# A change to a kernel

A Trainium2 kernel in Tile. Each change is traced through the code before it is run; then its result is given, and at the end why.

## The inputs

From the reference program:

~~~python
D_MODEL = 2048
BATCH = 1
SEQ = 1024
DEPTH = 1
GRID_W = 64
CTX_LEN = 256
N_MIXERS = 2
N_HEADS = 16
HEAD_DIM = D_MODEL // N_HEADS
NA_MAX_ROWS = 8
NA_COLS = 16
CONV_WIDTH = 3
N_EXPERTS = 16
EC_FACTOR = 2
D_FF_EXPERT = D_MODEL // 2
N_MOD = 6
RMS_EPS = 1e-6
NEG_INF = -1e30
N_CONV_LAYERS = (DEPTH + N_MIXERS - 1) // N_MIXERS
N_NA_LAYERS = DEPTH // N_MIXERS
kernel_name = "hybrid_shortconv_natten_ecmoe_dit"
_drawn_inputs = setup_inputs
def setup_inputs(seed: int = 0) -> dict:
    key = jax.random.key(seed)
    ks = jax.random.split(key, 20)
    D, F, E = D_MODEL, D_FF_EXPERT, N_EXPERTS
    nrm = jax.random.normal
    return {
        'x': nrm(ks[0], (BATCH, SEQ, D), jnp.float32),
        'c': nrm(ks[1], (BATCH, D), jnp.float32),
        'ctx': nrm(ks[2], (BATCH, CTX_LEN, D), jnp.float32),
        'c_ctx': nrm(ks[3], (D,), jnp.float32),
        'w_ada': nrm(ks[4], (DEPTH, D, N_MOD * D), jnp.float32) * (0.5 * D ** -0.5),
        'b_ada': nrm(ks[5], (DEPTH, N_MOD * D), jnp.float32) * 0.01,
        'norm_g': 1.0 + 0.02 * nrm(ks[6], (DEPTH, 2, D), jnp.float32),
        'conv_w_in': nrm(ks[7], (N_CONV_LAYERS, D, 3 * D), jnp.float32) * D ** -0.5,
        'conv_w': nrm(ks[8], (N_CONV_LAYERS, CONV_WIDTH, D), jnp.float32) * CONV_WIDTH ** -0.5,
        'conv_w_out': nrm(ks[9], (N_CONV_LAYERS, D, D), jnp.float32) * D ** -0.5,
        'attn_w_qkv': nrm(ks[10], (N_NA_LAYERS, D, 3 * D), jnp.float32) * D ** -0.5,
        'attn_w_out': nrm(ks[11], (N_NA_LAYERS, D, D), jnp.float32) * D ** -0.5,
        'attn_rpb': 0.1 * nrm(ks[12], (N_NA_LAYERS, N_HEADS, 2 * NA_MAX_ROWS - 1, 2 * NA_COLS - 1), jnp.float32),
        'w_router': nrm(ks[13], (DEPTH, D, E), jnp.float32) * D ** -0.5,
        'w1': nrm(ks[14], (DEPTH, E, D, F), jnp.float32) * D ** -0.5,
        'w3': nrm(ks[15], (DEPTH, E, D, F), jnp.float32) * D ** -0.5,
        'w2': nrm(ks[16], (DEPTH, E, F, D), jnp.float32) * F ** -0.5,
        'final_g': 1.0 + 0.02 * nrm(ks[17], (D,), jnp.float32),
    }
def setup_inputs(seed=0):
    import zlib
    import numpy as np
    out = dict(_drawn_inputs(seed))
    spreads = {}
    factors = {'b_ada': 3.645, 'norm_g': 3.933, 'final_g': 2.823}
    for name, (base, spread) in spreads.items():
        noise = np.random.default_rng([zlib.crc32(name.encode()), seed]).standard_normal(out[name].shape)
        drawn = base * np.exp(spread * noise) if base else spread * noise
        out[name] = __import__('jax').numpy.asarray(drawn.astype(out[name].dtype))
    for name, factor in factors.items():
        out[name] = (out[name] * factor).astype(out[name].dtype)
    return out
~~~

## The kernel

This version passes the check below. Parts that the changes do not touch are left out, as marked.

~~~python
from contextlib import ExitStack
import concourse.bass as bass
import concourse.tile as tile
from concourse import mybir
from concourse._compat import with_exitstack
F32 = mybir.dt.float32
F32R = mybir.dt.float32r
BF16 = mybir.dt.bfloat16
I32 = mybir.dt.int32
AF = mybir.ActivationFunctionType
OP = mybir.AluOpType
AX = mybir.AxisListType
P = 128
N = 1024
D = 2048
E = 16
F = 1024
CAP = 128
NC_ = N // P
KD = D // P
KF = F // P
EPS = 1e-6
NSLOT = 41
def dram(t, offset, *dims):
    return bass.AP(tensor=t.tensor, offset=t.offset + offset, ap=[list(d) for d in dims])
@with_exitstack
def hybrid_layer(ctx: ExitStack, tc: tile.TileContext, x, c, w_ada, b_ada, norm_g, w_in, w_conv, w_out,
# ... lines 28 to 31 left out
    consts = ctx.enter_context(tc.tile_pool(name="consts", bufs=1))
    slots = ctx.enter_context(tc.tile_pool(name="slots", bufs=NSLOT))
    scratch = ctx.enter_context(tc.tile_pool(name="scratch", bufs=1, space=bass.MemoryType.DRAM))
    psum = ctx.enter_context(tc.tile_pool(name="psum", bufs=2, space=bass.MemoryType.PSUM))
    ctx.enter_context(tc.manual_schedule())
    def slot(dtype=F32, name="s"):
        return slots.tile([P, 1024], dtype, name=name, tag="s")
    def acc_bank():
        return psum.tile([P, 512], F32, name="acc", tag="acc", bufs=6)
    def tr_bank():
        return psum.tile([P, 512], F32, name="tr", tag="tr", bufs=2)
    mm = nc.tensor.matmul
    def v3(t, b=128):
        return t.rearrange("p (a b) -> p a b", b=b)
    def split(raw, hi=None, lo=None):
        hi = slot(F32R, "hi") if hi is None else hi
        lo = slot(F32R, "lo") if lo is None else lo
        nc.scalar.copy(hi, raw)
        nc.vector.tensor_sub(lo, raw, hi.bitcast(F32))
        return hi, lo
    def rsqrt(y, v, t):
        nc.scalar.activation(y, v, AF.Sqrt)
        nc.vector.reciprocal(y, y)
        nc.vector.tensor_mul(t, y, y)
        nc.vector.tensor_mul(t, t, v)
        nc.vector.tensor_scalar(t, t, -0.5, 1.5, op0=OP.mult, op1=OP.add)
        nc.vector.tensor_mul(y, y, t)
    ident = consts.tile([P, P], F32, name="ident")
    iot = consts.tile([P, P], F32, name="iot")
    nc.gpsimd.iota(iot, pattern=[[1, P]], base=0, channel_multiplier=-1, allow_small_or_imprecise_dtypes=True)
    nc.vector.tensor_scalar(ident, iot, 0.0, None, op0=OP.is_equal)
    before = consts.tile([P, P], BF16, name="before")
    nc.vector.tensor_scalar(before, iot, 0.0, None, op0=OP.is_gt)
    ones_b = consts.tile([P, P], BF16, name="ones_b")
    nc.vector.memset(ones_b, 1.0)
    ones = consts.tile([P, 1], F32, name="ones")
# ... lines 68 to 72 left out
    rows = slot(name="rows")[:, :P]
    nc.scalar.dma_start(rows[0:16], dram(c, 0, [P, 16], [1, P]))
    nc.scalar.dma_start(rows[16:48], dram(norm_g, 0, [P, 32], [1, P]))
    nc.scalar.dma_start(rows[48:96], dram(w_conv, 0, [P, 48], [1, P]))
    nc.scalar.dma_start(rows[96:128], dram(b_ada, 0, [P, 32], [1, P]))
    xcol = []
    for j in range(KD):
        t = slot(name="xcol")
        nc.sync.dma_start(v3(t), dram(x, j * P, [D, P], [P * D, NC_], [1, P]))
        xcol.append(t)
    wr = consts.tile([P, KD, E], F32, name="wr")
    nc.scalar.dma_start(wr, dram(w_router, 0, [E, P], [P * E, KD], [1, E]))
    ps = tr_bank()
    nc.tensor.transpose(ps[:, :P], rows, ident)
    cols = consts.tile([P, P], F32, name="cols")
    nc.vector.tensor_copy(cols, ps[:, :P])
    silu_c = consts.tile([P, KD], F32, name="silu_c")
    nc.scalar.activation(silu_c, cols[:, 0:16], AF.Silu)
    ng1, ng2 = cols[:, 16:32], cols[:, 32:48]
    ba1 = cols[:, 96:112]
    nc.vector.tensor_scalar(cols[:, 112:128], cols[:, 112:128], 1.0, None, op0=OP.add)
    ba2 = cols[:, 112:128]
    def wc(i, j):
        return cols[:, 48 + 16 * i + j:49 + 16 * i + j]
    G1 = consts.tile([P, KD], F32, name="G1")
    S1 = consts.tile([P, KD], F32, name="S1")
    G2 = consts.tile([P, KD], F32, name="G2")
# ... lines 100 to 116 stand in the diff
        col = (2, 1, 0)[part] * D + j * P
# ... lines 118 to 125 stand in the diff
        t = slot(name="xT")
        for b in range(2):
            ps = tr_bank()
            for i in range(4):
                nc.tensor.transpose(ps[:, i * P:(i + 1) * P], xcol[j][:, (4 * b + i) * P:(4 * b + i + 1) * P], ident)
# ... lines 131 to 137 stand in the diff
        nc.vector.tensor_reduce(ss[:, j], v3(sq), axis=AX.X, op=OP.add)
        xcol[j] = None
    st = consts.tile([P, 3, NC_], F32, name="st")
    nc.vector.tensor_reduce(st[:, 0], ss.rearrange("p j c -> p c j"), axis=AX.X, op=OP.add)
    nc.vector.tensor_scalar(st[:, 1], st[:, 0], 1.0 / D, EPS, op0=OP.mult, op1=OP.add)
    rsqrt(st[:, 0], st[:, 1], st[:, 2])
    rrow = slot(name="rrow")
    for b in range(2):
        ps = tr_bank()
        for i in range(4):
            nc.tensor.transpose(ps[:, i * P:(i + 1) * P],
                                st[:, 0, 4 * b + i:4 * b + i + 1].to_broadcast([P, P]), ident)
        nc.scalar.copy(rrow[:, b * 512:(b + 1) * 512], ps)
    for j in range(KD):
        nc.gpsimd.tensor_tensor(xT_t[j], xT_t[j], rrow, op=OP.mult)
    raws, whl = {}, {}
    hhi, hlo = [None] * KD, [None] * KD
    def win_split(h):
        whl[h] = split(raws.pop(h))
    def conv_in_mm(banks, h, k8, first, last):
# ... lines 158 to 160 left out
        for i, (w, hh) in enumerate(((ws, hhi[k]), (ws, hlo[k]), (wl, hhi[k]))):
            for b in range(2):
                mm(banks[b], w, hh[:, b * 512:(b + 1) * 512], start=first and i == 0, stop=last and i == 2)
    banks = {n: [acc_bank(), acc_bank()] for n in range(3)}
    def conv_k(k):
        for n in range(3):
            conv_in_mm(banks[n], 2 * n + k // 8, k % 8, k == 0, k == KD - 1)
    def ada1_dve(i):
        g, q = divmod(i, 4)
        acc = ada1_acc[g]
        for kk in range(3):
            k = 4 * q + kk
            for m in range(2):
                w = v3(ada1_raw[i][m], 256)[:, kk]
                if k == 0:
                    nc.vector.tensor_scalar(acc[:, m], w, silu_c[:, k:k + 1], None, op0=OP.mult)
                else:
                    nc.vector.scalar_tensor_tensor(acc[:, m], w, silu_c[:, k:k + 1], acc[:, m],
                                                   op0=OP.mult, op1=OP.add)
    ada1_ps = {}
    def ada1_pe(i):
        g, q = divmod(i, 4)
        if q == 0:
            ada1_ps[g] = tr_bank()
        ps = ada1_ps[g]
        k = 4 * q + 3
        for m in range(2):
            w = v3(ada1_raw[i][m], 256)[:, 3]
            for b in range(2):
                mm(ps[:, 2 * m + b:2 * m + b + 1], w[:, b * P:(b + 1) * P], silu_c[:, k:k + 1],
                   start=q == 0 and m == 0 and b == 0, stop=False, skip_group_check=True)
    def hT(j):
        th = slot(name="hT")
        hi, lo = slot(F32R, "hi"), slot(F32R, "lo")
        nc.scalar.activation(hi, xT_t[j], AF.Identity, bias=S1[:, j:j + 1], scale=G1[:, j:j + 1])
        nc.scalar.activation(th, xT_t[j], AF.Identity, bias=S1[:, j:j + 1], scale=G1[:, j:j + 1])
        xT_t[j] = None
        hhi[j], hlo[j] = hi, lo
        return lambda: nc.vector.tensor_sub(lo, th, hi.bitcast(F32))
# ... lines 200 to 213 stand in the diff
                    win_split(2 * n)
# ... lines 215 to 240 stand in the diff
    ada_raw, ada_acc = {}, {}
    def ada_load(i):
        if i >= len(ada_loads):
            return
        u, kk = ada_loads[i]
        m, q = ada_units[u]
        col = m * D + q * 512
        if kk == 0:
            a = wp.tile([P, 512], F32, name="ada_acc")
            nc.gpsimd.memset(a, 0.0)
            nc.gpsimd.dma_start(a[0:1], dram(b_ada, col, [512, 1], [1, 512]))
            ada_acc[u] = a
        t = w4("ada_raw").rearrange("p (a b) -> p a b", b=512)
        nc.sync.dma_start(t, dram(w_ada, kk * 2 * P * 6 * D + col, [6 * D, P], [P * 6 * D, 2], [1, 512]))
        ada_raw[i] = t
    def ada_use(i):
# ... lines 257 to 260 left out
        t, a = ada_raw.pop(i), ada_acc[u]
        for r in range(2):
            k = 2 * kk + r
            nc.vector.scalar_tensor_tensor(a, t[:, r], silu_c[:, k:k + 1], a, op0=OP.mult, op1=OP.add)
        if kk < 7:
            return
        ps = tr_bank()
# ... lines 268 to 272 left out
        else:
# ... lines 274 to 278 left out
            else:
                nc.vector.scalar_tensor_tensor(G2[:, s], ps[:, :4], 1.0, ng2[:, s], op0=OP.add, op1=OP.mult)
    zd = scratch.tile([KD, P, N], F32, name="zd")
    conv = {}
    def evac(n):
        j, part = divmod(n, 3)
        bk = banks.pop(n)
        if part == 0:
            u = w4("u")
            for b in range(2):
                nc.scalar.copy(u[:, b * 512:(b + 1) * 512], bk[b])
            conv[j] = u
        elif part == 1:
            u = conv[j]
            for b in range(2):
                s = slice(b * 512, (b + 1) * 512)
                nc.vector.tensor_mul(u[:, s], bk[b], u[:, s])
            t = w4("cv")
            nc.vector.tensor_scalar(t, u, wc(1, j), None, op0=OP.mult)
            nc.vector.scalar_tensor_tensor(t[:, 1:], u[:, :N - 1], wc(0, j), t[:, 1:], op0=OP.mult, op1=OP.add)
            nc.vector.scalar_tensor_tensor(t[:, :N - 1], u[:, 1:], wc(2, j), t[:, :N - 1], op0=OP.mult, op1=OP.add)
            conv[j] = t
        else:
            t = conv.pop(j)
            for b in range(2):
                s = slice(b * 512, (b + 1) * 512)
                nc.vector.tensor_mul(t[:, s], bk[b], t[:, s])
# ... lines 306 to 320 stand in the diff
        i = wo_n[0]
        if i >= len(wo_seq):
            return
        pt, q, kp = wo_seq[i]
        t = slot(name="woraw")
        nc.sync.dma_start(v3(t, 512), dram(w_out, 2 * kp * P * D + q * 512, [D, P], [P * D, 2], [1, 512]))
        wraw[i] = t
        wo_n[0] += 1
    def wo_split():
        i = wo_n[1]
        if i >= len(wo_seq):
# ... lines 332 to 349 stand in the diff
        pre.append((lambda kp=kp: z_load(0, kp)))
        if kp:
            pre.append((lambda kp=kp: z_split(0, kp - 1)))
        if kp in (1, 2, 3, 4):
            pre.append(wo_load)
        if kp in (4, 5):
            pre.append(wo_split)
    pre.append(lambda: z_split(0, 6))
    pre.append(lambda: x_load(0, 0))
    LAST = NH - 2
    na = 0
    for i in range(2):
        ada_load(na + i)
    for h in range(6, NH):
        n, half = divmod(h, 2)
        if h + LA < NH:
            raws[h + LA] = load_win(h + LA)
        for _ in range(2):
# ... lines 368 to 372 left out
        if half == 0:
            banks[n] = [acc_bank(), acc_bank()]
        for k8 in range(8):
            conv_in_mm(banks[n], h, k8, half == 0 and k8 == 0, half == 1 and k8 == 7)
            if h >= LAST:
                for _ in range(2):
                    if pre:
                        pre.pop(0)()
        whl.pop(h)
        if half:
            evac(n)
    while pre:
        pre.pop(0)()
    z_load(0, 7)
    work.close()
    mp = ctx.enter_context(tc.tile_pool(name="moe", bufs=2))
    p2 = ctx.enter_context(ExitStack())
    big = p2.enter_context(tc.tile_pool(name="big", bufs=2))
    wrp = consts.tile([P, KD, E], F32, name="wrp")
    nc.vector.tensor_tensor(wrp, wr, G2[:, :, None].to_broadcast([P, KD, E]), op=OP.mult)
    ps = tr_bank()
    for k in range(KD):
        mm(ps[:, :E], S2[:, k:k + 1].to_broadcast([P, P]), wr[:, k], start=k == 0, stop=k == KD - 1)
    rbias = consts.tile([P, E], F32, name="rbias")
    nc.vector.tensor_copy(rbias, ps[:, :E])
    g1b = big.tile([P, D], F32, name="g1b", bufs=1)
# ... lines 399 to 409 stand in the diff
        mm(bank, zl[:, zs], wh[:, ws], start=False, stop=k == KD - 1)
    ss2 = consts.tile([P, NC_, 4], F32, name="ss2")
    r2 = consts.tile([P, NC_], F32, name="r2")
    aff = consts.tile([P, NC_, E], F32, name="aff")
# ... lines 414 to 421 stand in the diff
        nc.vector.tensor_mul(t, bank, g1b[:, q * 512:(q + 1) * 512])
        xq = xblock(ch, q)
# ... lines 424 to 437 stand in the diff
        for i in range(4):
            nc.tensor.transpose(ps[:, i * P:(i + 1) * P], xq[:, i * P:(i + 1) * P], ident)
        xT = big.tile([P, 512], F32, name="x1T")
# ... lines 441 to 453 stand in the diff
            out_logits(*log_todo.pop(0))
# ... lines 455 to 466 stand in the diff
        nc.scalar.activation(lg, lg, AF.Exp, accum_out=sm[:, 3:4])
        nc.vector.reciprocal(sm[:, 3:4], sm[:, 3:4])
        nc.vector.tensor_scalar(aff[:, ch], lg, sm[:, 3:4], None, op0=OP.mult)
    def wo_ready(key):
        while key not in wo:
# ... lines 472 to 487 stand in the diff
                        z_split(0, 7)
# ... lines 489 to 513 stand in the diff
        for k in range(KD):
            chunks.append((w1, e * D * F + k * P * F, F, k in NAT))
            chunks.append((w3, e * D * F + k * P * F, F, k in NAT))
    def down_chunks(e):
        for hf in range(2):
            for k in range(KF):
                chunks.append((w2, e * F * D + k * P * D + hf * 1024, D, False))
    NAT = (1, 3, 5, 7)
    up_chunks(0)
    for e in range(1, E):
        up_chunks(e)
        down_chunks(e - 1)
    down_chunks(E - 1)
# ... lines 527 to 529 left out
    nload = [0]
    nsplit = [0]
    def c_load():
        i = nload[0]
        if i >= len(chunks):
            return
        src, off, stride, _ = chunks[i]
        t = slot(name="craw")
        nc.sync.dma_start(t, dram(src, off, [stride, P], [1, 1024]))
        craw[i] = t
        nload[0] += 1
    def c_split():
        i = nsplit[0]
        if i >= len(chunks):
            return
        if not is_nat(i):
            chl[i] = split(craw.pop(i))
        nsplit[0] += 1
    rows_e, rank_ps, rank_n = {}, {}, {}
    def rank_rows(e, c0, c1):
        if c0 == 0:
            rows_e[e] = slot(name="arow")
        for b in range(c0 // 4, (c1 + 3) // 4):
            lo, hi = max(c0, 4 * b), min(c1, 4 * b + 4)
            ps = tr_bank()
            for ch in range(lo, hi):
                nc.tensor.transpose(ps[:, (ch - 4 * b) * P:(ch - 4 * b + 1) * P],
                                    aff[:, ch, e:e + 1].to_broadcast([P, P]), ident)
            nc.scalar.copy(rows_e[e][:, lo * P:hi * P], ps[:, (lo - 4 * b) * P:(hi - 4 * b) * P])
    def rank_part(e, src, t0, t1):
        if e not in rank_ps:
            rank_ps[e] = acc_bank()
            rank_n[e] = 0
        ps, row = rank_ps[e], rows_e[e]
        a = aff[:, src, e:e + 1]
        g = mp.tile([P, N + P], BF16, name="cmp")
        m = min(max(src + 1, t0), t1)
        if m > t0:
            nc.vector.tensor_scalar(g[:, t0 * P:m * P], row[:, t0 * P:m * P], a, None, op0=OP.is_lt)
        if t1 > m:
            nc.vector.tensor_scalar(g[:, m * P:t1 * P], row[:, m * P:t1 * P], a, None, op0=OP.is_le)
        own = t0 <= src < t1
        if own:
            nc.vector.scalar_tensor_tensor(g[:, N:], row[:, src * P:(src + 1) * P], a, before,
                                           op0=OP.is_equal, op1=OP.mult)
        todo_mm = [(t, g[:, t * P:(t + 1) * P]) for t in range(t0, t1)]
        if own:
            todo_mm.append((src, g[:, N:]))
        def count():
            for t, w in todo_mm:
                mm(ps[:, t:t + 1], w, ones_b[:, :1], start=rank_n[e] == 0, stop=True, skip_group_check=True)
                rank_n[e] += 1
        rank_todo.append(count)
    rank_todo = []
# ... lines 584 to 644 stand in the diff
    def gather(e):
        idx = info[e][1]
        g = rowsbuf()
        nc.gpsimd.indirect_dma_start(out=g, out_offset=None, in_=x1d[:, :],
                                     in_offset=bass.IndirectOffsetOnAxis(ap=idx[:, :1], axis=0))
# ... lines 650 to 658 stand in the diff
        g = xg[e]
        ps = tr_bank()
# ... lines 661 to 666 stand in the diff
            nc.scalar.activation(t[:, s], ps[:, i * P:(i + 1) * P], AF.Identity, bias=S2[:, k:k + 1],
                                 scale=G2[:, k:k + 1])
        s = slice((b % 2) * 512, (b % 2 + 1) * 512)
        split(t[:, s], hi[:, s], lo[:, s])
    def use_chunk(i, banks, sf, sh, sl, first, last):
        if is_nat(i):
            w = craw.pop(i)
            for b in range(2):
                mm(banks[b], sf, w[:, b * 512:(b + 1) * 512], start=first, stop=last)
            return
        wh, wl = chl.pop(i)
        for w, a, f, l in ((wh, sh, first, False), (wl, sh, False, False), (wh, sl, False, last)):
            for b in range(2):
                mm(banks[b], a, w[:, b * 512:(b + 1) * 512], start=f, stop=l)
    hmid, hT2 = {}, {}
    def gate_up(e, ab, ub):
        hm = slot(name="hm")
        for b in range(2):
            s = slice(b * 512, (b + 1) * 512)
            nc.scalar.activation(hm[:, s], ab[b], AF.Silu)
            nc.vector.tensor_mul(hm[:, s], ub[b], hm[:, s])
        hmid[e] = hm
    def hid_part(e, b):
        if b == 0:
            hT2[e] = (slot(F32R, "hh"), slot(F32R, "hl"))
        hh, hl = hT2[e]
        hm = hmid[e]
        ps = tr_bank()
        for i in range(4):
            nc.tensor.transpose(ps[:, i * P:(i + 1) * P], hm[:, (4 * b + i) * P:(4 * b + i + 1) * P], ident)
        s = slice(b * 512, (b + 1) * 512)
# ... lines 698 to 704 stand in the diff
        while nsplit[0] <= min(i + SL, len(chunks) - 1):
            c_split()
        if nload[0] - i < K:
            c_load()
        return i
    def seg_up(e, hooks):
        ab = [acc_bank() for _ in range(2)]
        ub = [acc_bank() for _ in range(2)]
        for k in range(KD):
            t, xh, xl = xe[e][k // 8]
            s = slice((k % 8) * P, (k % 8 + 1) * P)
            for bk in (ab, ub):
                use_chunk(next_chunk(), bk, t[:, s], xh[:, s], xl[:, s], k == 0, k == KD - 1)
            for f in hooks.get(k, ()):
                f()
        xe.pop(e)
        gate_up(e, ab, ub)
    def seg_down(e, hooks, emit):
        hh, hl = hT2[e]
        for hf in range(2):
            yb = [acc_bank() for _ in range(2)]
            for k in range(KF):
                s = slice(k * P, (k + 1) * P)
                use_chunk(next_chunk(), yb, None, hh[:, s], hl[:, s], k == 0, k == KF - 1)
                for f in hooks.get(8 * hf + k, ()):
                    f()
            emit(hf, yb)
        hT2.pop(e)
# ... lines 733 to 750 stand in the diff
    fin = ctx.enter_context(tc.tile_pool(name="fin", bufs=1))
    g2b = fin.tile([P, D], F32, name="g2b")
# ... lines 753 to 760 stand in the diff
            h[0].append(lambda: rank_rows(e, 0, NC_))
            for k in range(NC_ + 1):
                h[k].append(rank_flush)
                if k < NC_:
                    h[k].append(lambda k=k: rank_part(e, k, 0, NC_))
            h[9] += [lambda: select(e), lambda: gather(e)]
# ... lines 767 to 772 stand in the diff
    h = up_hooks(2)
    h[2].append(lambda: hid_part(0, 0))
    h[3].append(lambda: hid_part(0, 1))
    seg_up(1, h)
    for e in range(E - 2):
        h = {k: [] for k in range(16)}
        h[3].append(lambda: hid_part(e + 1, 0))
        h[4].append(lambda: hid_part(e + 1, 1))
        for b in range(4):
            h[7 + 2 * b].append(lambda b=b: xe_part(e + 2, b))
        down_scatter(e, h)
        seg_up(e + 2, up_hooks(e + 3))
    L = E - 1
    oht = slot(F32R, "oht")
    h = {k: [] for k in range(16)}
    h[3].append(lambda: hid_part(L, 0))
    h[4].append(lambda: hid_part(L, 1))
# ... lines 790 to 796 stand in the diff
    down_scatter(L - 1, h)
    fg = [slot(name="fg") for _ in range(2)]
    for hf in range(2):
        nc.scalar.dma_start(fg[hf], dram(final_g, hf * 1024, [0, P], [1, 1024]))
    res = {}
    def res_load(ch):
        res[ch] = [slot(name="fin") for _ in range(2)]
        for hf in range(2):
            nc.sync.dma_start(res[ch][hf], accd[ch * P:(ch + 1) * P, hf * 1024:(hf + 1) * 1024])
    sf = consts.tile([P, NC_, 8], F32, name="sf")
    y = rowsbuf()
    yhl = {}
    def combine(ch, hf):
        yh, yl = yhl[hf]
        o = oht[:, ch * P:(ch + 1) * P]
        bk = [acc_bank() for _ in range(2)]
        for b in range(2):
            s = slice(b * 512, (b + 1) * 512)
            mm(bk[b], o, yh[:, s], start=True, stop=False)
            mm(bk[b], o, yl[:, s], start=False, stop=True)
        t = res[ch][hf]
        for b in range(2):
            s = slice(b * 512, (b + 1) * 512)
            nc.vector.tensor_add(t[:, s], bk[b], t[:, s])
        sq = slot(name="sq")
        nc.scalar.activation(sq, t, AF.Square, accum_out=sf[:, ch, hf:hf + 1])
    def last_emit(hf, yb):
        y_evac(L, y, hf, yb)
        yhl[hf] = split(y[:, hf * 1024:(hf + 1) * 1024])
    h = {k: [] for k in range(16)}
    for ch in range(NC_):
# ... lines 828 to 843 stand in the diff
    import numpy as np
    import concourse.bacc as bacc
    from concourse.bass_utils import run_bass_kernel_spmd
    nc = bacc.Bacc("TRN2", target_bir_lowering=False, num_devices=1)
    arrays, args = {}, []
    for name in _INS:
        a = np.ascontiguousarray(inputs[name])
        arrays[name] = a
        args.append(nc.dram_tensor(name, a.shape, mybir.dt.from_np(a.dtype), kind="ExternalInput").ap())
    o = nc.dram_tensor("out", (1, N, D), F32, kind="ExternalOutput").ap()
# ... lines 854 to 857 left out
~~~

## The check

Each version is built for the chip and then run in the instruction-level simulator with its race detector on. The run must end, and the outputs must be finite and agree with the reference within bounds. A version can fail by a data race, a semaphore race, a deadlock, NaN or inf, wrong values, a read of memory that it has not written, or a refusal by the build. The simulator fills memory that was never written with NaN and refuses most reads of bytes that still belong to an earlier tile. Tile gives a tile its slot at its first write; tiles of one tag take their slots in the order in which the code first writes them, while other ready work may be reordered; a deadlock over slots is found when the kernel is built.

## Change 1, to the kernel above

~~~diff
--- before.py
+++ after.py
@@ -100,17 +100,18 @@
     S2 = consts.tile([P, KD], F32, name="S2")
     def w4(name):
         return wp.tile([P, 1024], F32, name=name, tag="w4", bufs=6)
-    ada1_acc, ada1_raw = {}, {}
-    def load_ada1(i):
-        if i >= 32:
-            return
-        g, q = divmod(i, 4)
-        ada1_raw[i] = []
-        for m in range(2):
-            t = w4("wa")
-            nc.sync.dma_start(v3(t, 256), dram(w_ada, q * 4 * P * 6 * D + m * D + g * 256,
-                                               [6 * D, P], [P * 6 * D, 4], [1, 256]))
-            ada1_raw[i].append(t)
+    ada1_acc, ada1_raw, ada1_n = {}, {}, [0]
+    def load_ada1(upto):
+        while ada1_n[0] < min(upto, 32):
+            i = ada1_n[0]
+            g, q = divmod(i, 4)
+            ada1_raw[i] = []
+            for m in range(2):
+                t = slot(name="wa") if m and i < 16 else w4("wa")
+                nc.sync.dma_start(v3(t, 256), dram(w_ada, q * 4 * P * 6 * D + m * D + g * 256,
+                                                   [6 * D, P], [P * 6 * D, 4], [1, 256]))
+                ada1_raw[i].append(t)
+            ada1_n[0] += 1
     def load_win(h):
         n, half = divmod(h, 2)
         j, part = divmod(n, 3)
@@ -118,8 +119,7 @@
         t = slot(name="wraw")
         nc.sync.dma_start(v3(t), dram(w_in, half * 8 * P * 3 * D + col, [3 * D, P], [P * 3 * D, 8], [1, P]))
         return t
-    for i in range(3):
-        load_ada1(i)
+    load_ada1(6)
     ss = consts.tile([P, KD, NC_], F32, name="ss")
     xT_t = []
     for j in range(KD):
@@ -131,7 +131,7 @@
             nc.scalar.copy(t[:, b * 512:(b + 1) * 512], ps)
         xT_t.append(t)
         sq = slot(name="sq")
-        if j % 3 == 2:
+        if j % 2 == 1:
             nc.scalar.activation(sq, xcol[j], AF.Square)
         else:
             nc.gpsimd.tensor_tensor(sq, xcol[j], xcol[j], op=OP.mult)
@@ -200,14 +200,23 @@
     for n in range(3):
         raws[2 * n] = load_win(2 * n)
     lo_todo = []
+    def ada1_finish(g):
+        ps = ada1_ps.pop(g)
+        d2 = slice(2 * g, 2 * g + 2)
+        nc.vector.tensor_add(S1[:, d2], ps[:, 0:2], ba1[:, d2])
+        nc.vector.tensor_add(G1[:, d2], ps[:, 2:4], ba2[:, d2])
+        nc.vector.tensor_mul(G1[:, d2], G1[:, d2], ng1[:, d2])
+        lo_todo.extend([hT(2 * g), hT(2 * g + 1)])
     for g in range(8):
         ada1_acc[g] = wp.tile([P, 2, 256], F32, name="ada_acc")
         for q in range(4):
             i = 4 * g + q
             ada1_dve(i)
             ada1_pe(i)
-            load_ada1(i + 3)
-            if lo_todo and q < 2:
+            load_ada1(i + (7 if i < 12 else 4))
+            if q == 0 and g:
+                ada1_finish(g - 1)
+            if q in (1, 2) and lo_todo:
                 lo_todo.pop(0)()
             if g == 1 and q == 0:
                 for n in range(3):
@@ -215,26 +224,25 @@
             if g == 5 and q == 0:
                 for n in range(3):
                     win_split(2 * n + 1)
-            if g and q in (1, 2):
-                conv_k(2 * (g - 1) + q - 1)
-                if 2 * (g - 1) + q - 1 == 7:
+            if g and q in (2, 3):
+                k = 2 * (g - 1) + q - 2
+                conv_k(k)
+                if k == 7:
                     for n in range(3):
                         whl.pop(2 * n)
                         raws[2 * n + 1] = load_win(2 * n + 1)
-        acc, ps = ada1_acc.pop(g), ada1_ps.pop(g)
+        acc, ps = ada1_acc.pop(g), ada1_ps[g]
         for m in range(2):
             for b in range(2):
                 mm(ps[:, 2 * m + b:2 * m + b + 1], acc[:, m, b * P:(b + 1) * P], ones, start=False, stop=True,
                    skip_group_check=True)
-        d2 = slice(2 * g, 2 * g + 2)
-        nc.vector.tensor_add(S1[:, d2], ps[:, 0:2], ba1[:, d2])
-        nc.vector.tensor_add(G1[:, d2], ps[:, 2:4], ba2[:, d2])
-        nc.vector.tensor_mul(G1[:, d2], G1[:, d2], ng1[:, d2])
-        lo_todo += [hT(2 * g), hT(2 * g + 1)]
-    for f in lo_todo:
-        f()
-    conv_k(14)
-    conv_k(15)
+    ada1_finish(7)
+    while lo_todo:
+        lo_todo.pop(0)()
+    for h in range(6, 9):
+        raws[h] = load_win(h)
+    for k in (14, 15):
+        conv_k(k)
     mods = scratch.tile([2, D], F32, name="mods")
     ada_units = [(m, q) for m in (2, 3, 4, 5) for q in range(4)]
     ada_loads = [(u, kk) for u in range(len(ada_units)) for kk in range(8)]
@@ -306,15 +314,16 @@
             nc.gpsimd.dma_start(zd[j], t)
     NH = 96
     LA = 4
-    for h in range(6, 6 + LA):
-        raws[h] = load_win(h)
     for n in range(3):
         whl.pop(2 * n + 1)
+    for h in range(9, 6 + LA):
+        raws[h] = load_win(h)
     win_split(6)
     win_split(7)
     for n in range(3):
         evac(n)
-    wo_seq = [(pt, q, kp) for pt in range(2) for q in range(4) for kp in range(8)]
+    PARTS = ((0, 3), (3, 3), (6, 2))
+    wo_seq = [(pt, q, kp) for pt in range(3) for q in range(4) for kp in range(8)]
     wraw, wo, zraw, zhl, xq_t = {}, {}, {}, {}, {}
     wo_n = [0, 0]
     def wo_load():
@@ -332,18 +341,25 @@
             return
         wo[wo_seq[i]] = split(wraw.pop(i))
         wo_n[1] += 1
-    def z_load(pt, kp):
-        t = slot(name="zraw")
-        nc.sync.dma_start(v3(t, 512),
-                          zd[2 * kp:2 * kp + 2, :, pt * 512:(pt + 1) * 512].rearrange("k p t -> p k t"))
-        zraw[pt, kp] = t
-    def z_split(pt, kp):
-        zhl[pt, kp] = split(zraw.pop((pt, kp)))
+    def zk(pt):
+        return 1024 // (PARTS[pt][1] * P)
+    def z_load(pt, i):
+        c0, n = PARTS[pt]
+        t = slot(name="zraw")[:, :zk(pt) * n * P]
+        nc.sync.dma_start(v3(t, n * P), zd[i * zk(pt):(i + 1) * zk(pt), :, c0 * P:(c0 + n) * P]
+                          .rearrange("k p t -> p k t"))
+        zraw[pt, i] = t
+    def z_split(pt, i):
+        raw = zraw.pop((pt, i))
+        w = zk(pt) * PARTS[pt][1] * P
+        zhl[pt, i] = split(raw, slot(F32R, "hi")[:, :w], slot(F32R, "lo")[:, :w])
     def x_load(pt, q):
+        c0, n = PARTS[pt]
         xq_t[pt, q] = []
-        for i in range(2):
-            t = slot(name="xq")
-            nc.sync.dma_start(v3(t, 512), dram(x, (pt * 4 + 2 * i) * P * D + q * 512, [D, P], [P * D, 2], [1, 512]))
+        for i in range(0, n, 2):
+            m = min(2, n - i)
+            t = slot(name="xq")[:, :m * 512]
+            nc.sync.dma_start(v3(t, 512), dram(x, (c0 + i) * P * D + q * 512, [D, P], [P * D, m], [1, 512]))
             xq_t[pt, q].append(t)
     pre = []
     for kp in range(7):
@@ -399,11 +415,11 @@
     nc.gpsimd.dma_start(g1b, mods[0:1].to_broadcast([P, D]))
     x1d = scratch.tile([N, D], F32, name="x1d")
     accd = scratch.tile([N, D], F32, name="accd")
-    def out_mm(bank, ch, q, k):
-        pt, i = divmod(ch, 4)
-        zh, zl = zhl[pt, k // 2]
+    def out_mm(bank, pt, i, q, k):
+        kz, n = zk(pt), PARTS[pt][1]
+        zh, zl = zhl[pt, k // kz]
         wh, wl = wo[pt, q, k // 2]
-        zs = slice((k % 2) * 512 + i * P, (k % 2) * 512 + (i + 1) * P)
+        zs = slice((k % kz) * n * P + i * P, (k % kz) * n * P + (i + 1) * P)
         ws = slice((k % 2) * 512, (k % 2 + 1) * 512)
         mm(bank, zh[:, zs], wh[:, ws], start=k == 0, stop=False)
         mm(bank, zh[:, zs], wl[:, ws], start=False, stop=False)
@@ -414,8 +430,11 @@
     lg = consts.tile([P, E], F32, name="lg")
     sm = consts.tile([P, 4], F32, name="sm")
     lbank = {}
+    def part_of(ch):
+        pt = 0 if ch < 3 else 1 if ch < 6 else 2
+        return pt, ch - PARTS[pt][0]
     def xblock(ch, q):
-        pt, i = divmod(ch, 4)
+        pt, i = part_of(ch)
         return xq_t[pt, q][i // 2][:, (i % 2) * 512:(i % 2 + 1) * 512]
     def out_evac(bank, ch, q):
         t = big.tile([P, 512], F32, name="tmp")
@@ -424,14 +443,13 @@
         nc.vector.tensor_add(xq, t, xq)
         nc.scalar.activation(t, xq, AF.Square, accum_out=ss2[:, ch, q:q + 1])
     def x1_store(pt, q):
-        for i in range(2):
-            for dst in (x1d, accd):
-                r0 = (pt * 4 + 2 * i) * P
-                nc.gpsimd.dma_start(dst[r0:r0 + 2 * P, q * 512:(q + 1) * 512].rearrange("(c p) d -> p c d", p=P),
-                                    v3(xq_t[pt, q][i], 512))
-    def x1_store_one(ch, q):
+        c0, n = PARTS[pt]
         for dst in (x1d, accd):
-            nc.gpsimd.dma_start(dst[ch * P:(ch + 1) * P, q * 512:(q + 1) * 512], xblock(ch, q))
+            for i in range(0, n, 2):
+                m = min(2, n - i)
+                r0 = (c0 + i) * P
+                nc.gpsimd.dma_start(dst[r0:r0 + m * P, q * 512:(q + 1) * 512].rearrange("(c p) d -> p c d", p=P),
+                                    v3(xq_t[pt, q][i // 2], 512))
     def out_transpose(ch, q):
         xq = xblock(ch, q)
         ps = tr_bank()
@@ -441,13 +459,13 @@
         nc.scalar.copy(xT, ps)
         return xT
     def out_logits(ch, q, xT):
-        pt, i0 = divmod(ch, 4)
+        pt, i0 = part_of(ch)
         if pt not in lbank:
             lbank[pt] = acc_bank()
         for i in range(4):
             k = 4 * q + i
             mm(lbank[pt][:, i0 * E:(i0 + 1) * E], xT[:, i * P:(i + 1) * P], wrp[:, k],
-               start=ch % 4 == 0 and k == 0, stop=k == KD - 1, skip_group_check=True)
+               start=i0 == 0 and k == 0, stop=k == KD - 1, skip_group_check=True)
     log_todo = []
     def router_step():
         if log_todo:
@@ -455,12 +473,14 @@
         if todo:
             t = todo.pop(0)
             log_todo.append((*t, out_transpose(*t)))
+    warm = consts.tile([P, 1], F32, name="warm")
     def softmax(ch):
-        pt, i0 = divmod(ch, 4)
+        pt, i0 = part_of(ch)
         r = r2[:, ch:ch + 1]
         nc.vector.tensor_reduce(sm[:, 0:1], ss2[:, ch], axis=AX.X, op=OP.add)
         nc.vector.tensor_scalar(sm[:, 0:1], sm[:, 0:1], 1.0 / D, EPS, op0=OP.mult, op1=OP.add)
         rsqrt(r, sm[:, 0:1], sm[:, 1:2])
+        nc.scalar.activation(warm, ones, AF.Exp)
         nc.vector.scalar_tensor_tensor(lg, lbank[pt][:, i0 * E:(i0 + 1) * E], r, rbias, op0=OP.mult, op1=OP.add)
         nc.vector.tensor_reduce(sm[:, 2:3], lg, axis=AX.X, op=OP.max)
         nc.vector.tensor_scalar(lg, lg, sm[:, 2:3], None, op0=OP.subtract)
@@ -472,16 +492,17 @@
             wo_load()
             wo_split()
     todo = []
-    pt1 = []
-    for pt in range(2):
+    h2 = {}
+    def out_part(pt, hooks):
+        c0, n = PARTS[pt]
+        kz = zk(pt)
         for q in range(4):
             if q < 3:
                 x_load(pt, q + 1)
-            elif pt == 0:
-                x_load(1, 0)
-            if pt == 1 and q == 3:
-                break
-            bk = [acc_bank() for _ in range(4)]
+            elif pt < 2:
+                x_load(pt + 1, 0)
+            bk = [acc_bank() for _ in range(n)]
+            nz = [0, 0]
             for k in range(KD):
                 if k % 2 == 0:
                     if pt == 0 and q == 0 and k == 14:
@@ -489,25 +510,31 @@
                     wo_ready((pt, q, k // 2))
                     wo_load()
                     wo_split()
-                for i in range(4):
-                    out_mm(bk[i], 4 * pt + i, q, k)
-                if k % 3 == 2:
+                for i in range(n):
+                    out_mm(bk[i], pt, i, q, k)
+                if k % 3 == 2 or k == 15:
                     router_step()
                 if k % 2 == 1:
                     wo.pop((pt, q, k // 2))
-                    if pt == 0 and q == 3:
-                        zhl.pop((0, k // 2))
-                        z_load(1, k // 2)
-                        if k > 1:
-                            z_split(1, k // 2 - 1)
-            if pt == 0 and q == 3:
-                z_split(1, 7)
-            if pt == 1 and q == 0:
-                for i in range(4):
-                    softmax(i)
-            for i in range(4):
-                out_evac(bk[i], 4 * pt + i, q)
-                todo.append((4 * pt + i, q))
+                if q == 3 and k % kz == kz - 1:
+                    zhl.pop((pt, k // kz))
+                    if pt < 2:
+                        nn = KD // zk(pt + 1)
+                        while nz[0] < nn and nz[0] * (KD // kz) <= (k // kz) * nn:
+                            if nz[0] > nz[1]:
+                                z_split(pt + 1, nz[1])
+                                nz[1] += 1
+                            z_load(pt + 1, nz[0])
+                            nz[0] += 1
+                for f in hooks.get((q, k), ()):
+                    f()
+            if q == 3 and pt < 2:
+                while nz[1] < KD // zk(pt + 1):
+                    z_split(pt + 1, nz[1])
+                    nz[1] += 1
+            for i in range(n):
+                out_evac(bk[i], c0 + i, q)
+                todo.append((c0 + i, q))
             x1_store(pt, q)
     chunks = []
     def up_chunks(e):
@@ -584,61 +611,58 @@
     def rank_flush():
         while rank_todo:
             rank_todo.pop(0)()
-    K = 20
-    for i in range(4):
-        ch = 4 + i
-        bank = acc_bank()
-        for k in range(KD):
-            if i == 0 and k % 2 == 0:
-                wo_ready((1, 3, k // 2))
-                wo_load()
-                wo_split()
-            out_mm(bank, ch, 3, k)
-            if k in (2, 3, 5, 8, 11) if i == 0 else k in (2, 4):
-                router_step()
-                if i and k == 4:
-                    softmax(ch - 1)
-            if i == 3 and k == 5:
-                rank_rows(0, 0, 7)
-            if i == 3 and k >= 6:
-                rank_flush()
-                if k - 6 < 7:
-                    rank_part(0, k - 6, 0, 7)
-            if i == 3 and k % 2 == 1:
-                wo.pop((1, 3, k // 2))
-                zhl.pop((1, k // 2))
-                for _ in range(3):
-                    if nload[0] < K:
-                        c_load()
-        out_evac(bank, ch, 3)
-        x1_store_one(ch, 3)
-        todo.append((ch, 3))
-    router_step()
-    router_step()
+    K0, K1, K, SL = 5, 22, 20, 3
+    def prefetch(n, limit):
+        for _ in range(n):
+            if nload[0] < limit:
+                c_load()
+    out_part(0, {})
+    hooks = {(0, 12): [lambda: softmax(0), lambda: softmax(1), lambda: softmax(2)]}
+    for q in range(3):
+        hooks[q, 13] = [lambda: prefetch(2, K0)]
+    out_part(1, hooks)
+    hooks = {(0, 12): [lambda: softmax(3), lambda: softmax(4), lambda: softmax(5)],
+             (1, 0): [lambda: rank_rows(0, 0, 6)]}
+    for c_ in range(6):
+        hooks.setdefault((1, 2 * c_ + 2), []).append(lambda c_=c_: rank_part(0, c_, 0, 6))
+        hooks.setdefault((1, 2 * c_ + 4), []).insert(0, rank_flush)
+    for q in range(4):
+        for k in range(1, 16, 2):
+            hooks.setdefault((q, k), []).append(lambda q=q, k=k: prefetch(1 if k % 4 == 3 else q // 3,
+                                                                         K1 + max(0, 2 * (4 * q + k // 4 - 12))))
+    out_part(2, hooks)
+    for _ in range(SL):
+        c_split()
+    while todo or log_todo:
+        router_step()
+    softmax(6)
     softmax(7)
-    while nload[0] < K:
+    while nload[0] < K1 + 8:
         c_load()
-    aux = consts.tile([P, NC_, E, 3], F32, name="aux")
+    aux = consts.tile([P, NC_, E, 6], F32R, name="aux")
     tok = consts.tile([P, NC_], F32, name="tok")
     nc.gpsimd.iota(tok, pattern=[[P, NC_]], base=0, channel_multiplier=1, allow_small_or_imprecise_dtypes=True)
     nc.gpsimd.tensor_copy(aux[:, :, :, 0], tok[:, :, None].to_broadcast([P, NC_, E]))
-    nc.gpsimd.tensor_copy(aux[:, :, :, 1], aff)
-    nc.gpsimd.tensor_copy(aux[:, :, :, 2], r2[:, :, None].to_broadcast([P, NC_, E]))
+    nc.gpsimd.tensor_copy(aux[:, :, :, 5], tok[:, :, None].to_broadcast([P, NC_, E]))
+    for i, v in ((1, aff), (3, r2[:, :, None].to_broadcast([P, NC_, E]))):
+        nc.gpsimd.tensor_copy(aux[:, :, :, i], v)
+        nc.gpsimd.tensor_tensor(aux[:, :, :, i + 1], v, aux[:, :, :, i].bitcast(F32), op=OP.subtract)
     info, xg, oh_t = {}, {}, {}
     def select(e):
         pos = mp.tile([P, NC_], F32, name="pos")
         nc.vector.tensor_copy(pos, rank_ps.pop(e)[:, :NC_])
-        oh = slot(name="oh")
+        oh = slot(F32R, "oh")
         oh_t[e] = oh
         nc.vector.tensor_tensor(v3(oh), slot_ids[:, None, :].to_broadcast([P, NC_, P]),
                                 pos[:, :, None].to_broadcast([P, NC_, P]), op=OP.is_equal)
         ps = tr_bank()
         for k in range(NC_):
-            mm(ps[:, :3], oh[:, k * P:(k + 1) * P], aux[:, k, e], start=k == 0, stop=k == NC_ - 1)
+            mm(ps[:, :6], oh[:, k * P:(k + 1) * P], aux[:, k, e], start=k == 0, stop=k == NC_ - 1)
         inf = mp.tile([P, 4], F32, name="inf", bufs=4)
-        nc.vector.tensor_copy(inf[:, :3], ps[:, :3])
         idx = mp.tile([P, 1], I32, name="idx", bufs=4)
-        nc.vector.tensor_copy(idx, inf[:, 0:1])
+        nc.vector.tensor_copy(idx, ps[:, 0:1])
+        nc.vector.tensor_copy(inf[:, 0:2], ps[:, 2:5:2])
+        nc.vector.tensor_add(inf[:, 2:4], ps[:, 1:4:2], inf[:, 0:2])
         info[e] = (inf, idx)
     def rowsbuf():
         return fin.tile([P, D], F32, name="rowsbuf", bufs=2)
@@ -650,9 +674,9 @@
         xg[e] = g
     def gathered(e):
         g = xg[e]
-        nc.vector.tensor_scalar(g, g, info[e][0][:, 2:3], None, op0=OP.mult)
+        nc.vector.tensor_scalar(g, g, info[e][0][:, 3:4], None, op0=OP.mult)
     xe = {}
-    def xe_part(e, b):
+    def xe_part(e, b, quick=False):
         if b == 0:
             xe[e] = [[slot(name="xe"), slot(F32R, "hi"), slot(F32R, "lo")] for _ in range(2)]
         t, hi, lo = xe[e][b // 2]
@@ -661,6 +685,17 @@
         for i in range(4):
             k = 4 * b + i
             nc.tensor.transpose(ps[:, i * P:(i + 1) * P], g[:, k * P:(k + 1) * P], ident)
+        s = slice((b % 2) * 512, (b % 2 + 1) * 512)
+        if quick:
+            for i in range(4):
+                k = 4 * b + i
+                sk = slice((k % 8) * P, (k % 8 + 1) * P)
+                nc.scalar.activation(hi[:, sk], ps[:, i * P:(i + 1) * P], AF.Identity, bias=S2[:, k:k + 1],
+                                     scale=G2[:, k:k + 1])
+                nc.vector.tensor_scalar(t[:, sk], ps[:, i * P:(i + 1) * P], G2[:, k:k + 1], S2[:, k:k + 1],
+                                        op0=OP.mult, op1=OP.add)
+            nc.vector.tensor_sub(lo[:, s], t[:, s], hi[:, s].bitcast(F32))
+            return
         for i in range(4):
             k = 4 * b + i
             s = slice((k % 8) * P, (k % 8 + 1) * P)
@@ -698,7 +733,6 @@
         nc.scalar.copy(hh[:, s], ps)
         nc.vector.tensor_sub(hl[:, s], ps, hh[:, s].bitcast(F32))
     step = [0]
-    SL = 3
     def next_chunk():
         i = step[0]
         step[0] += 1
@@ -733,18 +767,19 @@
     def y_evac(e, y, hf, yb):
         for b in range(2):
             s = slice(hf * 1024 + b * 512, hf * 1024 + (b + 1) * 512)
-            nc.vector.scalar_tensor_tensor(y[:, s], yb[b], info[e][0][:, 1:2], g2b[:, s], op0=OP.mult, op1=OP.mult)
+            nc.vector.scalar_tensor_tensor(y[:, s], yb[b], info[e][0][:, 2:3], g2b[:, s], op0=OP.mult, op1=OP.mult)
     def down_scatter(e, hooks):
         y = rowsbuf()
         seg_down(e, hooks, lambda hf, yb: y_evac(e, y, hf, yb))
         nc.gpsimd.indirect_dma_start(out=accd[:, :],
                                      out_offset=bass.IndirectOffsetOnAxis(ap=info[e][1][:, :1], axis=0),
                                      in_=y, in_offset=None, compute_op=OP.add)
-    rank_rows(0, 7, 8)
-    rank_part(0, 7, 0, 8)
+    rank_rows(0, 6, 8)
+    for c_ in (6, 7):
+        rank_part(0, c_, 0, 8)
     rank_flush()
-    for c_ in range(7):
-        rank_part(0, c_, 7, 8)
+    for c_ in range(6):
+        rank_part(0, c_, 6, 8)
         rank_flush()
     select(0)
     p2.close()
@@ -753,8 +788,8 @@
     gather(0)
     nc.gpsimd.dma_start(g2b, mods[1:2].to_broadcast([P, D]))
     gathered(0)
-    for b in range(4):
-        xe_part(0, b)
+    for b in range(2):
+        xe_part(0, b, True)
     def up_hooks(e):
         h = {k: [] for k in range(KD)}
         if e < E:
@@ -767,6 +802,8 @@
             h[14].append(lambda: gathered(e))
         return h
     h = up_hooks(1)
+    h[0].insert(0, lambda: xe_part(0, 2, True))
+    h[1].insert(0, lambda: xe_part(0, 3, True))
     seg_up(0, h)
     for b in range(4):
         xe_part(1, b)
@@ -790,7 +827,7 @@
     def oht_part(b):
         ps = tr_bank()
         for i in range(4):
-            nc.tensor.transpose(ps[:, i * P:(i + 1) * P], oh_t[L][:, (4 * b + i) * P:(4 * b + i + 1) * P], ident)
+            nc.tensor.transpose(ps[:, i * P:(i + 1) * P], oh_t[L][:, (4 * b + i) * P:(4 * b + i + 1) * P].bitcast(F32), ident)
         nc.scalar.copy(oht[:, b * 512:(b + 1) * 512], ps)
     h[6].append(lambda: oht_part(0))
     h[7].append(lambda: oht_part(1))
@@ -828,16 +865,26 @@
         h[ch].append(lambda ch=ch: res_load(ch))
         h[8 + ch].append(lambda ch=ch: combine(ch, 0))
     seg_down(L, h, last_emit)
+    def finish(c0):
+        f = sf[:, c0:c0 + 2]
+        nc.vector.tensor_add(f[:, :, 2], f[:, :, 0], f[:, :, 1])
+        nc.vector.tensor_scalar(f[:, :, 2], f[:, :, 2], 1.0 / D, EPS, op0=OP.mult, op1=OP.add)
+        rsqrt(f[:, :, 3], f[:, :, 2], f[:, :, 4])
+        for ch in (c0, c0 + 1):
+            r = sf[:, ch, 3:4]
+            for hf in range(2):
+                t = res[ch][hf]
+                if hf and ch % 2:
+                    nc.scalar.activation(t, t, AF.Copy, scale=r)
+                    nc.gpsimd.tensor_tensor(t, t, fg[hf], op=OP.mult)
+                else:
+                    nc.vector.scalar_tensor_tensor(t, t, r, fg[hf], op0=OP.mult, op1=OP.mult)
+                nc.sync.dma_start(out[ch * P:(ch + 1) * P, hf * 1024:(hf + 1) * 1024], t)
     for ch in range(NC_):
         combine(ch, 1)
-        f = sf[:, ch]
-        nc.vector.tensor_add(f[:, 2:3], f[:, 0:1], f[:, 1:2])
-        nc.vector.tensor_scalar(f[:, 2:3], f[:, 2:3], 1.0 / D, EPS, op0=OP.mult, op1=OP.add)
-        rsqrt(f[:, 3:4], f[:, 2:3], f[:, 4:5])
-        for hf in range(2):
-            t = res[ch][hf]
-            nc.vector.scalar_tensor_tensor(t, t, f[:, 3:4], fg[hf], op0=OP.mult, op1=OP.mult)
-            nc.sync.dma_start(out[ch * P:(ch + 1) * P, hf * 1024:(hf + 1) * 1024], t)
+        if ch % 2 and ch > 1:
+            finish(ch - 3)
+    finish(NC_ - 2)
 _INS = ["x", "c", "w_ada", "b_ada", "norm_g", "conv_w_in", "conv_w", "conv_w_out", "w_router", "w1", "w3", "w2",
         "final_g"]
 def kernel(**inputs):
~~~

### Trace

1. Hunks, in order.
- `load_ada1(upto)`: deeper prefetch; `m=1` tiles of `i<16` move from tag `w4` (6 slots) to tag `s` (41 slots).
- `load_ada1(6)` before the xT loop; Square alternates by `j % 2`.
- `ada1_finish(g)` is deferred one group, holding its `tr` bank (2 slots); `conv_k` moves to q 2, 3.
- `load_win(6..8)` moves before `conv_k(14)`.
- `PARTS` of 3, 3, 2 chunks: `z_load`, `z_split`, `x_load`, `out_mm`, `xblock`, `x1_store`, `out_logits`, `out_part`; tags `s`, `acc`.
- `warm` Exp in `softmax`; `prefetch` with K0=5, K1=22, `K1 + 8`.
- `aux` becomes F32R with 6 columns, written on GpSimd; `select` uses an F32R matmul; `inf` columns move.
- `xe_part(quick)`: ScalarE and VectorE both read one `tr` bank.
- Rank calls for expert 0; `.bitcast(F32)` in `oht_part`; `finish(c0)`.

2. Tag `s` at the start. `rows` 1, `xcol` 16, `wa` for i=0..5: 6, total 23. The xT loop adds one `xT` and frees one `xcol` per trip, plus `sq`: about 24. Then `rrow` (freed after the multiplies) and 3 `wraw`: 16+6+3=25. At g=1, q=0: `wa` live for i up to 10 less those used, at most 7; `hT` twice adds 6 and frees 2 `xT`; three splits turn 3 into 6. About 14+6+7+7=34. At g=3, q=0 (i=12): `xT` 10, `hhi/hlo` 12, `th` 2, `whl` 6, `wa` 13..15 3: 33. At g=5, q=0: `xT` 6, `h` 20, `th` 2, `whl` 6 plus a transient: 35. After g=7: 32 + 6 `whl` + 3 `wraw` = 41, exactly NSLOT, with `th` freed before by `lo_todo` and `xT` by the activations in `hT`. `conv_k(14)`, `conv_k(15)` need no new slot, and their readers free the 6 `whl` before `load_win(9)`. Fits.

3. Tag `w4`. i<16 takes one tile each. `load_ada1(i + 7)` after use of i leaves i+1..i+6: 6 live. At i=11, upto 18: i=12..15 one each, 16 and 17 two each: 8 tiles against `bufs=6`. Does this block? The load for a `w4` slot waits on the Sync queue for older tiles' readers. At i=10, upto 17: 11..15 is 5, plus 2 for i=16: 7. The seventh tile needs the release of tile 11, read by `ada1_dve(11)` and `ada1_pe(11)`, written later in the code. Those readers need only load 11, issued earlier on Sync. A cycle needs an instruction between them on VectorE or TensorE that waits on a Sync DMA behind the stalled one. At i=10 (g=2, q=2): `lo_todo`, `conv_k(2)` use `whl[0,2,4]`, split at g=1. At i=11: tile 16's pair needs 11 freed, tile 17's pair needs 12 and 13. Between come `conv_k(3)`, the `ones` matmuls, `ada1_finish(2)`, none fed by a later Sync load. From i=12, upto i+4: at i=15, 16..18 is 6 tiles. The `load_win(1,3,5)` at k=7 (g=4, q=3, i=19) follow loads 20..22, 6 tiles, no excess. The stall at i=10, 11 resolves if the scheduler permits a write to wait for a reader placed later in code under `manual_schedule()`; those semantics are not printed. With first writes taking slots and waiting engines independent, no cycle forms.

4. `tr` banks: `ada1_ps[g]` taken at q=0, `ada1_ps[g-1]` freed by `ada1_finish` just after: 2 live. `hT(2g-2)` runs at q=0, its `lo` at q=1; `conv_k(2g-2)` at q=2; second `lo` at q=2, used q=3. Written before read. `ada_acc` bufs is in unseen lines.

5. z indices. `zk`: 1024//384=2 for parts 0, 1; 1024//256=4 for part 2. Widths 768 and 1024. `out_mm` pt 0, k=15, i=2: `zs` = 384+256..768, inside. Handover pt 0→1, nn=8: at k=1, `0*8 <= 0` loads 0; k=3, `8 <= 8` splits 0, loads 1; k=15 loads 7; the tail splits 7. pt 1→2, nn=4: k//2=0 loads 0; `8 <= 4*j` at j=2; 16 at j=4; 24 at j=6; tail splits 3. All 4 loaded. `x_load` n=3: tiles of 1024 and 512; `xblock` i=2 reads tile 1, `0:512`; `x1_store` matches.

6. Router order. Steps per q: k=2, 5, 8, 11, 14, 15. After pt 0, q=3, `todo` holds three entries. pt 1, q=0: k=2 transposes, k=5, 8, 11 give logits for chunks 0, 1, 2. `softmax` at (0,12) follows. Same for chunks 3..5 in pt 2. `lbank`: one `start` for i0=0, k=0, other chunks on disjoint columns with clear bits overwrite first; the Trainium skill, "PSUM — Partial Sum Buffer", names this idiom as working. `acc` banks: pt 1 q=0: 3 `bk` + `lbank[0]`; pt 2: 2 + `lbank[2]` + `rank_ps` + `lbank[1]` early. At most 5 of 6.

7. Tag `s` in the out phase. pt 1, q=3: `zhl` 16, `xq` about 5, `craw` 5, `wo` and `wraw` about 4+3: mid 30s, falling as z shrinks. pt 2: `zhl` 8, `xq` up to 3, `arow` 1, `wo` about 7. Prefetch: 4 per q for q<3, 5+12=17; q=3 gives 8 more with limit 22+2*(k//4), reaching 25. With `wo` exhausted and `zhl` popping, 25+8+2+few stays under 41. Then three `c_split`: NAT = k 1, 3, 5, 7, chunks 0, 1 split, 2 natural: +2. Loads to 30: 32, `arow` 1, `oh` 1, `xq` 1 until the last router step: 35. `xe_part(0,0)` first writes 3 tiles (b=0, 1 use `xe[0][0]`); `oh` for expert 0 is freed after its matmuls: 32+3=35. Hook k=0 writes 3 more, `rank_rows(1)` 1: 39, while `next_chunk` splits to i+3: chunks 3 natural, 4 and 5 split after 0 and 1 are freed. `nload - i < 20` blocks new loads until i=11. Peak about 39 to 40.

8. Ranking: hooks cover src 0..5 × targets 0..5, flush at k=4..14; then src 6, 7 × 0..7, src 0..5 × 6..7. Complete. `cmp` has 2 bufs; two `rank_part` calls precede one flush. Fits. `start` fires once.

9. `select`. `ps` columns: tok, aff hi, aff lo, r hi, r lo, tok. `ps[:, 2:5:2]` = lo pair, `ps[:, 1:4:2]` = hi pair; `inf[2]` = aff, `inf[3]` = r, matching `y_evac` and `gathered`. One PSUM input per instruction. All six `aux` columns are written. Token ids up to 1023 need 10 significant bits in F32R; the Trainium skill does not say how F32R rounds. Whether GpSimd may write F32R, including `subtract` output, is also not said. `aux` is written after `softmax(7)`.

10. Quick path: both engines read one `tr` tile; Tile orders same-bank accesses of two engines within a tensor. `hi`, `t` halves are written before `tensor_sub`. Parts 2, 3 are first read at k=8.

11. `finish`: called with 0 (ch=3), 2 (ch=5), 4 (ch=7), then 6. Each follows both `combine(ch, 1)`. `AF.Copy` with pointer `scale=r` is new; the skill notes special operand handling for Copy without stating a refusal of scale. `warm` reads `ones`, [P,1].

12. No fault follows for certain. Risks, ranked: slot excess on `w4` at i=10, 11 and tight `s` counts; F32R writes on GpSimd and on VectorE `is_equal`; token id rounding. The riskiest new access is the `wa` load beyond 6 slots, closed by `ada1_dve(i)`/`ada1_pe(i)` depending only on earlier loads. The forecast is a pass.

Verdict before the run: it passes the check (chance of passing: 62 in 100).

### Result

The version passed the check.

## Why change 1 passed

A near version deadlocked:

~~~text
DeadlockException: Deadlock detected!
Tile lo_1327 (needed by I-1341, InstTensorTensor from kernel.py::199) is waiting for a slot of tag 's' of pool 'slots' (bufs=41); all of that tag's slots are held by hT_1325, hT_1330, hi_1003, hi_1008, hi_1012, hi_1016, hi_1020, hi_1128, hi_1133, hi_1241, hi_1246, hi_1326, hi_1331, hi_545, hi_550, hi_670, hi_675, hi_779, hi_784, hi_884, hi_889, lo_1004, lo_1009, lo_1013, lo_1017, lo_1021, lo_1129, lo_1134, lo_1242, lo_1247, lo_546, lo_551, lo_671, lo_676, lo_780, lo_785, lo_885, lo_890, wraw_1335, wraw_1337, wraw_1339.
If the tiles on a line above must be live at the same time, raise bufs= for their tag or give some of them another tag.
[cut]
~~~

From that version to this one:

~~~diff
--- before.py
+++ after.py
@@ -238,8 +238,9 @@
                    skip_group_check=True)
     ada1_finish(7)
+    while lo_todo:
+        lo_todo.pop(0)()
     for h in range(6, 9):
         raws[h] = load_win(h)
     for k in (14, 15):
-        lo_todo.pop(0)()
         conv_k(k)
     mods = scratch.tile([2, D], F32, name="mods")
@@ -617,9 +618,9 @@
                 c_load()
     out_part(0, {})
-    hooks = {(0, 9): [lambda: softmax(0), lambda: softmax(1), lambda: softmax(2)]}
+    hooks = {(0, 12): [lambda: softmax(0), lambda: softmax(1), lambda: softmax(2)]}
     for q in range(3):
-        hooks[q, 12] = [lambda: prefetch(2, K0)]
+        hooks[q, 13] = [lambda: prefetch(2, K0)]
     out_part(1, hooks)
-    hooks = {(0, 9): [lambda: softmax(3), lambda: softmax(4), lambda: softmax(5)],
+    hooks = {(0, 12): [lambda: softmax(3), lambda: softmax(4), lambda: softmax(5)],
              (1, 0): [lambda: rank_rows(0, 0, 6)]}
     for c_ in range(6):
~~~

The place that decides it is tag `s` (`NSLOT = 41`) right after `ada1_finish(7)`. By the stated rule, a tile takes its slot at its first write, and tiles of one tag are first written in code order. After `ada1_finish(7)` the live tiles are 16 `hi` and 14 `lo` from `hT`, 6 `whl` and 2 `hT`: 38.

`while lo_todo: lo_todo.pop(0)()` writes each remaining `lo` (39) and frees its `hT` (38). Only then does `for h in range(6, 9): raws[h] = load_win(h)` take three slots: 32 + 6 + 3 = 41. `conv_k(14)` and `conv_k(15)` need no slot, and they release the six `whl`.

The near version ran the `lo_todo` pops after those loads. Its message lists 2 `hT`, 19 `hi` (16 + 3), 17 `lo` (14 + 3) and 3 `wraw`: 41. `lo_1327`, written by the `tensor_sub` I-1341, needed a 42nd slot.

No holder could leave. An `hT` is freed only by its `tensor_sub`. The `hi` and `lo` tiles from `hT` are read again by every later `conv_in_mm` group. The `whl` tiles wait for `conv_k(14)` and `conv_k(15)`, which read the missing `lo` tiles. The `wraw` tiles wait for `win_split`, later in the code and itself needing slots. Tile found this while building, so no program existed. The second hunk moves hooks of `out_part`, which come later in the code than the stuck write; the message names none of their tiles.

The simulator pass does not settle float32r behaviour of `aux` on a chip (not run).

The trace in hindsight. Step 2 decided it: "32 + 6 `whl` + 3 `wraw` = 41"; step 12 ranked `w4` above it.

False:
- Step 2, "`hhi/hlo` 12 … 33": two `lo` are unwritten, so 10 and 31; "`h` 20" is 18, and 35 is 33. "`hT` twice adds 6" at g=1, q=0 is 4 for the same reason; with 6 `wa` live the count peaks at 31, not 34.
- Step 7, "39": 29 chunk tiles, 6 `xe`, 1 `arow` make 36. "4 and 5 split after 0 and 1 are freed": chunk 4 splits before chunk 1 is used. "`xq` up to 3" in pt 2 is 4 at q=0: the two tiles of pt 1, q=3 still wait for their router steps. "`arow` 1, `oh` 1, `xq` 1 … 35": `xq` is last read before the loads to 30 and `arow` before `oh` is written, so 33.
- Step 10, "Parts 2, 3 are first read at k=8": part 3 at k=12.

Settled for build and simulator: the `w4` excess (7, then 8, against 6), F32R writes, token ids, `AF.Copy` with `scale=r`. Steps 3, 4 and 7 rested on unprinted `manual_schedule()` behaviour, `wp` and `is_nat`.

To carry over. When a prefetch is moved earlier in a tag that is nearly full, count the live tiles at each first write in code order. Include writes deferred in a lambda, which need their new slot before they free the old one.
